# A change to a kernel

A Trainium2 kernel in Tile. Each change is traced through the code before it is run; then its result is given, and at the end why.

## The inputs

From the reference program:

~~~python
D_MODEL = 2048
BATCH = 1
SEQ = 256
DEPTH = 2
N_A_LAYERS = DEPTH // 2
N_B_LAYERS = DEPTH - N_A_LAYERS
SSM_EXPAND = 2
D_INNER = SSM_EXPAND * D_MODEL
SSM_HEAD_DIM = 64
SSM_HEADS = D_INNER // SSM_HEAD_DIM
SSM_GROUPS = 8
SSM_HEADS_PER_GROUP = SSM_HEADS // SSM_GROUPS
SSM_STATE = 128
CONV_K = 4
SSD_CHUNK = 256
CONV_DIM = D_INNER + 2 * SSM_GROUPS * SSM_STATE
A_IN_DIM = D_INNER + CONV_DIM + SSM_HEADS
GNORM_GROUPS = SSM_GROUPS
ATT_HEADS = 16
ATT_HEAD_DIM = D_MODEL // ATT_HEADS
ATT_WIDTH = ATT_HEADS * ATT_HEAD_DIM
B_IN_DIM = 2 * ATT_WIDTH
KV_DIM = 2 * ATT_WIDTH
MOBA_BLOCK = 256
MOBA_TOPK = 3
Q_CHUNK = 32
ROPE_THETA = 10000.0
EPS = 1e-5
kernel_name = "yoco_mamba2_moba_hybrid"
_drawn_inputs = setup_inputs
def setup_inputs(seed: int = 0) -> dict:
    key = jax.random.key(seed)
    ks = jax.random.split(key, 20)
    f32 = jnp.float32
    def nrm(k, shape, scale):
        return jax.random.normal(k, shape, f32) * scale
    def gain(k, shape):
        return 1.0 + 0.01 * jax.random.normal(k, shape, f32)
    dt = jnp.exp(jax.random.uniform(ks[5], (N_A_LAYERS, SSM_HEADS), f32)
                 * (math.log(0.1) - math.log(0.001)) + math.log(0.001))
    dt_bias = dt + jnp.log(-jnp.expm1(-dt))
    return {
        "x": jax.random.normal(ks[0], (BATCH, SEQ, D_MODEL), f32),
        "a_norm_g": gain(ks[1], (N_A_LAYERS, D_MODEL)),
        "a_w_in": nrm(ks[2], (N_A_LAYERS, D_MODEL, A_IN_DIM), D_MODEL ** -0.5),
        "a_conv_w": nrm(ks[3], (N_A_LAYERS, CONV_K, CONV_DIM), CONV_K ** -0.5),
        "a_conv_b": nrm(ks[4], (N_A_LAYERS, CONV_DIM), 0.01),
        "a_dt_bias": dt_bias,
        "a_A_log": jnp.log(jax.random.uniform(ks[6], (N_A_LAYERS, SSM_HEADS), f32, 1.0, 16.0)),
        "a_D": 1.0 + 0.1 * jax.random.normal(ks[7], (N_A_LAYERS, SSM_HEADS), f32),
        "a_gnorm_g": gain(ks[8], (N_A_LAYERS, D_INNER)),
        "a_w_out": nrm(ks[9], (N_A_LAYERS, D_INNER, D_MODEL), D_INNER ** -0.5),
        "kv_norm_g": gain(ks[10], (D_MODEL,)),
        "w_kv": nrm(ks[11], (D_MODEL, KV_DIM), D_MODEL ** -0.5),
        "b_norm_g": gain(ks[12], (N_B_LAYERS, D_MODEL)),
        "b_w_in": nrm(ks[13], (N_B_LAYERS, D_MODEL, B_IN_DIM), D_MODEL ** -0.5),
        "b_w_out": nrm(ks[14], (N_B_LAYERS, ATT_WIDTH, D_MODEL), ATT_WIDTH ** -0.5),
        "final_norm_g": gain(ks[15], (D_MODEL,)),
    }
def setup_inputs(seed=0):
    import zlib
    import numpy as np
    out = dict(_drawn_inputs(seed))
    spreads = {}
    factors = {'a_norm_g': 5.022,
     'a_conv_b': 5.757,
     'a_gnorm_g': 7.993,
     'kv_norm_g': 8.0,
     'b_norm_g': 8.0,
     'final_norm_g': 166.176,
     'a_D': 12.813}
    for name, (base, spread) in spreads.items():
        noise = np.random.default_rng([zlib.crc32(name.encode()), seed]).standard_normal(out[name].shape)
        drawn = base * np.exp(spread * noise) if base else spread * noise
        out[name] = __import__('jax').numpy.asarray(drawn.astype(out[name].dtype))
    for name, factor in factors.items():
        out[name] = (out[name] * factor).astype(out[name].dtype)
    return out
~~~

## The kernel

This version passes the check below. Parts that the changes do not touch are left out, as marked.

~~~python
import math
from contextlib import ExitStack
import concourse.bass as bass
import concourse.tile as tile
from concourse import mybir
from concourse._compat import with_exitstack
from concourse.masks import make_identity
F32 = mybir.dt.float32
F32R = mybir.dt.float32r
I32 = mybir.dt.int32
AF = mybir.ActivationFunctionType
OP = mybir.AluOpType
P = 128
L = 256
D = 2048
DI = 4096
CONV = 6144
NIN = 10304
G = 8
NH = 16
NEG = -1.0e30
EPS = 1e-5
RAW_BUFS = 4
HI_BUFS = 5
LOOK = 3
MAIN_BANKS = 4
LAG = 1500.0
MARGIN = 750.0
MARGIN_PE = 3000.0
ORDER = "B0 d0 C0 x0 z0 x1 z1 z3 x2 B1 z2 x3 o0 o1 C1 x4 o2 z4 x5 z5 o3 x6 z6 o10 x7 o11 o12 o21 z7 o23 o13 o22 o20 p0 p1 p2 p3".split()
LOAD = 4700.0
WRITE = 5000.0
READ = 7000.0
CALM = 7000.0
STREAM = "z7"
LULL = 1500.0
CROSS = 180.0
class Slots:
    def __init__(self, pool, sizes, banks=None):
        self.pool, self.banks, self.held = pool, banks, {}
        self.shape = {t: shape for t, (shape, _) in sizes.items()}
        self.idle = {t: list(range(n)) for t, (_, n) in sizes.items()}
    def free(self, tag):
        return len(self.idle[tag])
    def make(self, tag, i):
        return self.pool.tile(self.shape[tag], F32, name=tag, tag=f"{tag}{i}", bufs=1)
    def take(self, tag):
        assert self.idle[tag], tag
        i = self.idle[tag].pop(0)
        t = self.make(tag, i)
        self.held[t.tensor.name, t.offset] = tag, i
        if self.banks is not None:
            self.banks.add(t.tensor.name)
        return t
    def give(self, key):
        tag, i = self.held.pop(key)
        self.idle[tag].append(i)
class Parts(Slots):
    def __init__(self, pool, tag, place, shape, n):
        super().__init__(pool, {tag: (shape, n)})
        self.place, self.n, self.tile = place, n, None
    def make(self, tag, i):
        if self.tile is None:
            rows, *cols = self.shape[tag]
            self.tile = self.pool.tile([rows, self.n, *cols], F32, name=tag, tag=self.place)
        return self.tile[:, i]
class Clock:
    def __init__(self):
        self.writes, self.reads, self.last, self.banks = {}, {}, 0.0, set()
    def part(self, a):
        if a.tensor.name in self.banks:
            return a.tensor.name, 0, 0
        row = a.ap[0][0]
        first = a.offset % row if row else a.offset
        return a.tensor.name, first, first + sum(step * (n - 1) for step, n in a.ap[1:])
    def after(self, log, part, engine):
        name, lo, hi = part
        return max([end + (engine.latency if by is engine else CROSS) for x, y, end, by in log.get(name, ())
                    if x <= hi and y >= lo], default=0.0)
    def put(self, log, part, end, engine):
        name, lo, hi = part
        log[name] = [e for e in log.get(name, ()) if e[0] < lo or e[1] > hi][-7:] + [(lo, hi, end, engine)]
class Paced:
    def __init__(self, clock, engine, cost, latency):
        self.clock, self.engine, self.cost, self.latency, self.ns = clock, engine, cost, latency, 0.0
    def __getattr__(self, name):
        call = getattr(self.engine, name)
        def run(out, *args, **kw):
            c = self.clock
            ins = [c.part(a) for a in (*args, *kw.values()) if isinstance(a, bass.AP)]
            to = c.part(out)
            start = max([self.ns, c.after(c.writes, to, self), c.after(c.reads, to, self)]
                        + [c.after(c.writes, i, self) for i in ins])
            self.ns = c.last = start + self.cost(name, out, args, kw)
            c.put(c.writes, to, self.ns, self)
            for i in ins:
                c.put(c.reads, i, self.ns, self)
            return call(out, *args, **kw)
        return run
class Side:
    def __init__(self, clock, engines):
        self.gens, self.clock, self.engines = [], clock, engines
    def add(self, gen, ready=None):
        self.gens.append([gen, ready, self.clock.last])
    def advance(self, entry):
        gen, ready, _ = entry
        if ready is not None and not ready():
            return 0
        before = [e.ns for e in self.engines]
# ... lines 110 to 118 left out
    def some(self, most):
        PE = self.engines[0]
        for entry in list(self.gens):
            if most <= 0 or any(e.ns > PE.ns + LAG for e in self.engines):
                return
            if entry[2] <= PE.ns - (MARGIN_PE if getattr(entry[1], "pe", False) else MARGIN):
                most -= self.advance(entry)
    def step(self):
        return sum([self.advance(entry) for entry in list(self.gens)])
@with_exitstack
def trunk_kernel(ctx: ExitStack, tc: tile.TileContext, x, a_norm_g, a_w_in, a_conv_w, a_conv_b,
# ... lines 130 to 133 left out
    def is_ap(v):
        return isinstance(v, bass.AP)
    def pe_cost(name, out, args, kw):
        n = math.prod(out.shape[1:])
        if name == "transpose":
            return n / 1.2
        if kw["rhs"].dtype == F32R:
            return n / 2.4 + 13.5
        return 4 * n / 2.4 * (0.56 if out.shape[0] == 64 else 1.02)
    def act_cost(name, out, args, kw):
        fixed = 50.0 if args[0].tensor.name in clock.banks else 93.0
        return math.prod(out.shape[1:]) / 1.2 + fixed + 94.0 * sum(
            is_ap(kw.get(k)) for k in ("scale", "bias", "accum_out"))
    def dve_cost(name, out, args, kw):
        n = max(math.prod(a.shape[1:]) for a in (out, *filter(is_ap, args)))
        scalars = {"tensor_scalar": args[1:3], "scalar_tensor_tensor": args[1:2]}.get(name, ())
        return n / 0.96 + 69.0 + 60.0 * sum(map(is_ap, scalars))
    PE = Paced(clock, nc.tensor, pe_cost, 0.0)
    ACT = Paced(clock, nc.scalar, act_cost, 143.0)
    DVE = Paced(clock, nc.vector, dve_cost, 127.0)
    POOL, SP = nc.gpsimd, nc.sync
    def dram(t, offset, ap):
        return bass.AP(tensor=t.tensor, offset=t.offset + offset, ap=ap)
    const = ctx.enter_context(tc.tile_pool(name="const", bufs=1))
    big = ctx.enter_context(tc.tile_pool(name="big", bufs=1))
    wts = ctx.enter_context(tc.tile_pool(name="wts", bufs=RAW_BUFS))
    hbm = ctx.enter_context(tc.tile_pool(name="hbm", bufs=1, space=bass.MemoryType.DRAM))
    psum = ctx.enter_context(tc.tile_pool(name="psum", bufs=1, space=bass.MemoryType.PSUM))
    scratch = ExitStack()
    work = scratch.enter_context(tc.tile_pool(name="ssd", bufs=2, reuse_waits="tile"))
    S = [Slots(work, {"T": ([P, 512], 2), "u": ([P, 4, L], 1), "xs": ([P, 4, L], 4), "xd": ([P, 2, 512], 1),
                      "cb": ([P, 384], 4), "em": ([P, 2, 384], 4), "z": ([P, 1024], 1)})]
    banks = Slots(psum, {"s": ([P, 512], 8 - MAIN_BANKS)}, clock.banks)
    spare = Parts(big, "U", "y5", [P, 1024], 2)
    B = {}
    ctx.enter_context(tc.manual_schedule())
    side = Side(clock, [PE, ACT, DVE])
    def of(tag):
        return next(s for s in (banks, S[0], spare) if tag in s.shape)
    def can(*tags):
        def ready():
            return all(of(t).free(t) >= tags.count(t) for t in tags)
        ready.pe = "s" in tags
        return ready
    def take(tag):
        return of(tag).take(tag)
    freed = []
    def give(*tiles):
        for t in tiles:
            key = t.tensor.name, t.offset
            freed.append((next(s for s in (banks, S[0], spare) if key in s.held), key, clock.last))
    def settle(until):
        for f in [f for f in freed if f[2] <= until]:
            f[0].give(f[1])
            freed.remove(f)
    def force(until):
        settle(math.inf)
        hurry[0] = True
        while not until():
            assert side.step(), "side work waits for itself"
            settle(math.inf)
        hurry[0] = False
    def some(most):
        settle(PE.ns - MARGIN)
        side.some(most)
    def copied(t, begin=0.0, issue=700.0):
        copies[0] = max(PE.ns, copies[0], begin) + issue
        clock.put(clock.writes, clock.part(t), copies[0] + READ, POOL)
        return copies[0] + READ
    hurry = [False]
    quiet = [0.0]
    def lull(more=0.0):
        return hurry[0] or PE.ns >= quiet[0] + more
    def begun_now(begin=0.0):
        quiet[0] = max(PE.ns, quiet[0], begin) + LULL
    def make_room(tag):
        force(can(tag))
    blocks = []
    def block(w, ncols, col, ks, operand, form, evac, key):
        blocks.append(dict(w=w, ncols=ncols, col=col, ks=ks, operand=operand, form=form, evac=evac, key=key))
    units = []
    def lay_out():
        for b in blocks:
            ks = b["ks"][::16 if b["form"] == "dt" else 2]
            if b["form"] == "rows":
                units.extend([(b, k, None) for k in ks[:3]] + [(b, k, j) for j in (0, 1) for k in ks[3:]])
            else:
                units.extend((b, k, None) for k in ks)
        def late(first, n, m):
            i = next(i for i, u in enumerate(units) if u[0] is first)
            p, q = units[i:i + n], units[i + n:i + 2 * n]
            units[i:i + 2 * n] = p[:n - m] + q[:n - m] + p[n - m:] + q[n - m:]
        late(blocks[n_out], 4, 2)
        late(blocks[n_fin], 8, 2)
    RAW, HI, LO = {}, {}, {}
    loads, copies, ended = [0.0], [0.0], {}
    def load(u):
        if u >= len(units) or units[u][2] == 1:
            return
        b, k, _ = units[u]
        if b["form"] == "dt":
            t = wts.tile([P, 16, 64], F32, name="raw_dt", tag="raw")
            src = dram(b["w"], b["col"], [[b["ncols"], P], [P * b["ncols"], 16], [1, 64]])
        else:
            t = wts.tile([P, 2, 512], F32, name="raw", tag="raw")
            src = dram(b["w"], k * P * b["ncols"] + b["col"], [[b["ncols"], P], [P * b["ncols"], 2], [1, 512]])
        if u:
            SP.dma_start(t, src)
        else:
            for i in range(2):
                SP.dma_start(t[:, i, :], dram(b["w"], i * P * b["ncols"] + b["col"], [[b["ncols"], P], [1, 512]]))
        RAW[u] = t
        loads[0] = max(loads[0] + 1200.0, DVE.ns)
        clock.put(clock.writes, clock.part(t), loads[0] + LOAD, SP)
    def split(u):
        b, k, j = units[u]
        if j == 1:
            HI[u], LO[u] = HI.pop(("kept", k)), LO.pop(("kept", k))
            return lambda: None
        t = RAW.pop(u)
        if b["form"] == "dt":
            HI[u] = big.tile([P, 16, P], F32R, name="dtp", tag="y6")
            hi, lo = HI[u][:, :, :64], HI[u][:, :, 64:]
        else:
            hi = wts.tile([P, 2, 512], F32R, name="hi", tag="hi", bufs=HI_BUFS)
            lo = wts.tile([P, 2, 512], F32R, name="lo", tag="lo", bufs=HI_BUFS)
            HI[u], LO[u] = hi, lo
        if j == 0:
            HI["kept", k], LO["kept", k] = hi, lo
        ACT.ns = max(ACT.ns, ended.get(u - HI_BUFS, 0.0))
        if not u:
            def part(i):
                ACT.activation(hi[:, i, :], t[:, i, :], AF.Copy)
                DVE.tensor_sub(lo[:, i, :], t[:, i, :], hi[:, i, :].bitcast(F32))
            return part
        ACT.activation(hi, t, AF.Copy)
        return lambda: DVE.tensor_sub(lo, t, hi.bitcast(F32))
    accs = {}
    def bank(name):
        t = psum.tile([P, 512], F32, name=name, tag="mm", bufs=MAIN_BANKS)
        clock.banks.add(t.tensor.name)
        return t
    def products(u):
        b, k, row = units[u]
        acc = accs.setdefault(id(b), {})
        if b["form"] == "dt":
            ps, w = bank("ps_dt"), HI.pop(u)
            for i in range(16):
                PE.matmul(ps, lhsT=w[:, i, :], rhs=b["operand"](i), start=i == 0, stop=i == 15)
            b["evac"](ps)
            some(4)
            return
        hi, lo, k0, k1 = HI.pop(u), LO.pop(u), b["ks"][0], b["ks"][-1]
        last = k + 1 == k1
        rows = (0, 1) if row is None else (row,)
        for j in rows:
            if k == k0:
                acc[j] = bank("ps")
            for i in range(2):
                xo = b["operand"](k + i)
                first, end = k + i == k0, k + i == k1
                xh, xl = xo[:, j * P:(j + 1) * P], xo[:, L + j * P:L + (j + 1) * P]
                PE.matmul(acc[j], lhsT=xh, rhs=hi[:, i, :], start=first, stop=False)
                PE.matmul(acc[j], lhsT=xl, rhs=hi[:, i, :], start=False, stop=False)
                PE.matmul(acc[j], lhsT=xh, rhs=lo[:, i, :], start=False, stop=end)
                if not end:
                    some(2)
            if last:
                b["evac"](acc[j], j)
            if u < 8:
                next(prep, None)
            some(2)
    turned = [0]
    def turn(ps, t, rows=None):
        if rows is not None:
            ACT.activation(ps, ps, AF.Copy, scale=rows[:, t:t + 1])
        if t == 0:
            make_room("U")
            st["U"] = take("U")
            turned[0] += 1
            st["D"] = hbm.tile([L, 512], F32, name="turned", tag=f"D{turned[0] % 2}")
        make_room("T")
        T, U, D = take("T"), st["U"], st["D"]
        DVE.transpose(T.rearrange("p (q j l) -> p q j l", q=4, j=4), ps.rearrange("p (j q l) -> p q j l", q=4, j=4))
        SP.dma_start(D[t * P:(t + 1) * P, :], T)
        written = DVE.ns + WRITE
        freed.append((S[0], (T.tensor.name, T.offset), written))
        if t:
            for q in range(4):
                src = bass.AP(tensor=D.tensor, offset=D.offset + q * P, ap=[[512, 32], [32 * 512, 8], [1, P]])
                POOL.dma_start(U[32 * q:32 * q + 32].rearrange("p (b c) -> p b c", b=8), src)
            begun_now(written)
            return U, copied(U, written, 4 * 600.0)
        return U, None
    def by_channel(U):
        return U.rearrange("p (b j l) -> p j b l", b=8, j=4)
    def in_32s(a):
        return a.rearrange("p j (b l) -> p j b l", l=32)
    ga = const.tile([16, P], F32, name="ga", tag="c1")
    SP.dma_start(ga, dram(a_norm_g, 0, [[P, 16], [1, P]]))
    xl = [big.tile([P, D], F32, name=f"xl{t}", tag=f"y{4 + t}") for t in range(2)]
    xv = x[0].rearrange("(t p) d -> p t d", p=P)
    def load_x(h):
        for t in range(2):
            SP.dma_start(xl[t][:, h * 512:(h + 1) * 512], xv[:, t, h * 512:(h + 1) * 512])
    load_x(0)
    ident = const.tile([P, P], F32, name="ident")
    make_identity(nc, ident)
    em = take("em")
    vec = em[:112, 1, :P]
    row = 0
    for src, n in ((a_conv_b, 48), (a_gnorm_g, 32), (kv_norm_g, 16), (b_norm_g, 16)):
        POOL.dma_start(vec[row:row + n, :], dram(src, 0, [[P, n], [1, P]]))
        row += n
    cwr = em[:, 0, :256].rearrange("p (a b) -> p a b", a=2)[:96]
    POOL.dma_start(cwr, dram(a_conv_w, 0, [[P, 96], [96 * P, 2], [1, P]]))
    dta = const.tile([64, 2], F32, name="dta")
    POOL.dma_start(dta[:, 0:1], dram(a_dt_bias, 0, [[1, 64], [1, 1]]))
    POOL.dma_start(dta[:, 1:2], dram(a_A_log, 0, [[1, 64], [1, 1]]))
    dr = const.tile([32, 2], F32, name="dr")
    POOL.dma_start(dr, dram(a_D, 0, [[2, 32], [1, 2]]))
    tri = const.tile([P, 384], F32, name="tri", tag="c0")
    POOL.memset(tri, 1.0)
    for c in (0, 256):
        POOL.affine_select(out=tri[:, c:c + P], in_=tri[:, c:c + P], compare_op=OP.is_ge, fill=0.0, base=0,
                           pattern=[[1, P]], channel_multiplier=-1)
    def rsqrt(t, count):
        v, h, y, a = (t[:, i, :] for i in range(4))
        DVE.tensor_scalar(v, v, 1.0 / count, EPS, op0=OP.mult, op1=OP.add)
        if DVE.ns > PE.ns:
            yield
        DVE.tensor_scalar(y.bitcast(I32), v.bitcast(I32), 1, None, op0=OP.logical_shift_right)
        DVE.tensor_scalar(h, v, -0.5, None, op0=OP.mult)
        if DVE.ns > PE.ns:
            yield
        DVE.tensor_scalar(y.bitcast(I32), y.bitcast(I32), -1, 0x5F3759DF, op0=OP.mult, op1=OP.add)
        if DVE.ns > PE.ns:
            yield
        for _ in range(3):
            DVE.tensor_mul(a, y, y)
            if DVE.ns > PE.ns:
                yield
            DVE.tensor_mul(a, a, h)
            if DVE.ns > PE.ns:
                yield
            DVE.scalar_tensor_tensor(y, a, 1.5, y, op0=OP.add, op1=OP.mult)
            if DVE.ns > PE.ns:
                yield
    def root(t, count):
        v, h, y, a = (t[:, i, :] for i in range(4))
        DVE.tensor_scalar(v, v, 1.0 / count, EPS, op0=OP.mult, op1=OP.add)
        ACT.activation(h, v, AF.Sqrt)
        DVE.reciprocal(y, h)
        DVE.tensor_mul(a, y, y)
        DVE.tensor_mul(a, a, v)
        DVE.tensor_scalar(a, a, -0.5, 1.5, op0=OP.mult, op1=OP.add)
        DVE.tensor_mul(y, y, a)
    ones = const.tile([P, 2], F32, name="ones")
    DVE.memset(ones[:, 0:1], 1.0)
    ACT.activation(ones[:, 1:2], ones[:, 0:1], AF.Sqrt)
    ss = const.tile([P, 2, 4], F32, name="ss")
    early = big.tile([P, 2, 1024], F32, name="early", tag="y6")
    DVE.memset(early[:, 0, 512:512 + P], 1.0)
    warm = take("s")
    def warm_up():
        w = early[:, 0, 512:512 + P]
        PE.matmul(warm.rearrange("p (a c) -> p a c", a=4), lhsT=w, rhs=w[:, None, :].to_broadcast([P, 4, P]),
                  start=True, stop=True)
    warm_up()
    g_a = const.tile([P, 16], F32, name="g_a")
    pa = take("s")
    PE.transpose(pa[:, :16], ga, ident[:16, :16])
    ACT.activation(g_a, pa[:, :16], AF.Copy)
    banks.give((pa.tensor.name, pa.offset))
    warm_up()
    nt = const.tile([P, 4, 2], F32, name="r0")
    r0 = nt[:, 2, :]
    r0h = const.tile([P, 2], F32, name="r0h")
    def squares(h):
        ACT.activation(early[:, 0, :512], xl[0][:, h * 512:(h + 1) * 512], AF.Square, accum_out=ss[:, 0, h:h + 1])
        v = xl[1][:, h * 512:(h + 1) * 512]
        DVE.scalar_tensor_tensor(early[:, 1, :512], v, 1.0, v, op0=OP.mult, op1=OP.mult, accum_out=ss[:, 1, h:h + 1])
    def first_norm():
        DVE.tensor_reduce(nt[:, 0, :], ss, axis=mybir.AxisListType.X, op=OP.add)
        root(nt, D)
        DVE.tensor_scalar(r0h, r0, 0.5, None, op0=OP.mult)
    gv = const.tile([P, 112], F32, name="gv")
    cbias = const.tile([P, 48], F32, name="cbias")
    g_gn, g_kv, g_b = gv[:, 48:80], gv[:, 80:96], gv[:, 96:112]
    dw = em[:32, 1, P:2 * P].rearrange("p (a b) -> p a b", a=2)
    Dv = const.tile([P, 32], F32, name="Dv")
    cw = const.tile([P, 192], F32, name="cw")
    negA = const.tile([64, 1], F32, name="negA")
    def parameters():
        p = take("s")
        PE.transpose(p[:, 0:32], dw.rearrange("p a b -> p (a b)"), ident[:32, :32])
        PE.transpose(p[:, 128:224], cwr[:, 0, :], ident[:96, :96])
        PE.transpose(p[:, 224:320], cwr[:, 1, :], ident[:96, :96])
        PE.transpose(p[:, 320:432], vec, ident[:112, :112])
        ACT.activation(Dv, p[:, 0:32], AF.Copy)
        ACT.activation(cw, p[:, 128:320], AF.Copy, scale=0.5)
        ACT.activation(gv, p[:, 320:432], AF.Copy)
        give(p, em)
        DVE.tensor_scalar(cbias, gv[:, 0:48], 0.5, None, op0=OP.mult)
        ACT.activation(negA, dta[:, 1:2], AF.Exp)
        DVE.tensor_scalar(negA, negA, -1.0, None, op0=OP.mult)
    def operand(dst, v, gain):
        ACT.activation(dst[:, :L], v, AF.Copy, scale=gain)
        DVE.scalar_tensor_tensor(dst[:, L:], v, gain, dst[:, :L].bitcast(F32), op0=OP.mult, op1=OP.subtract)
    def operands(dst, v, n=L):
        ACT.activation(dst[:, :, :n], v, AF.Copy)
        DVE.tensor_sub(dst[:, :, n:], v, dst[:, :, :n].bitcast(F32))
    hT = big.tile([P, 16, 2 * L], F32R, name="hT", tag="op")
    yn = {}
    st = {}
    when = {}
    def h_gen():
        for k in range(16):
            p = take("s")[:, :L]
            for t in range(2):
                PE.transpose(p[:, t * P:(t + 1) * P], xl[t][:, k * P:(k + 1) * P], ident)
            operand(hT[:, k, :], p, g_a[:, k:k + 1])
            st["h", k] = True
            banks.give((p.tensor.name, p.offset))
            yield
    def dt_evac(ps):
        w = big.tile([P, 5, L], F32, name="dtw", tag="y7")
        v, t, t2 = (w[0:64, i, :] for i in range(3))
        ACT.activation(t, ps[0:64, L:], AF.Copy)
        DVE.tensor_copy(t2, ps[64:128, :L])
        DVE.tensor_add(v, ps[0:64, :L], t)
        DVE.tensor_add(v, v, t2)
        make_room("s")
        p = take("s")[:, :L]
        for i in range(2):
            PE.transpose(p[:, i * P:(i + 1) * P], r0[:, i:i + 1].to_broadcast([P, P]), ident)
        DVE.tensor_mul(v, v, p[0:64])
        give(p)
        DVE.tensor_scalar(v, v, dta[:, 0:1], None, op0=OP.add)
        side.add(dt_gen(w))
    def dt_gen(w):
        u, m, e, s, s2 = (w[0:64, i, :] for i in range(5))
        DVE.scalar_tensor_tensor(m, u, -1.0, u, op0=OP.mult, op1=OP.min)
        yield
        ACT.activation(e, m, AF.Exp)
        yield
        DVE.tensor_scalar(m, e, 2.0, None, op0=OP.add)
        DVE.reciprocal(s2, m)
        DVE.tensor_mul(s, e, s2)
        yield
        DVE.tensor_mul(s2, s, s)
        DVE.tensor_scalar(m, s2, 1.0 / 17, None, op0=OP.mult)
        for n in range(7, 0, -1):
            DVE.scalar_tensor_tensor(m, m, 1.0 / (2 * n + 1), s2, op0=OP.add, op1=OP.mult)
            if n % 2:
                yield
        DVE.scalar_tensor_tensor(m, m, 1.0, s, op0=OP.add, op1=OP.mult)
        DVE.tensor_scalar(e, u, 0.0, None, op0=OP.max)
        dt = s2
        DVE.scalar_tensor_tensor(dt, m, 2.0, e, op0=OP.mult, op1=OP.add)
        yield
        a, b = m, e
        DVE.tensor_scalar(b, dt, negA, None, op0=OP.mult)
        POOL.memset(u, 1.0)
        yield
        DVE.tensor_tensor_scan(a, u, b, 0.0, OP.mult, OP.add)
        yield
        AC = hbm.tile([64, L], F32, name="AC")
        POOL.dma_start(AC, a)
        st["AC"] = AC
        b = w[:, 2, :]
        DVE.tensor_copy(b[64:128, :], a)
        DVE.tensor_copy(b[0:64, :], dt)
        yield DVE.ns + 3000.0
        yield can("s")
        p = take("s")[:, :L].rearrange("p (t c) -> p t c", t=2)
        for t in range(2):
            PE.transpose(p[:, t, :], b[:, t * P:(t + 1) * P], ident)
        yield
        dal = const.tile([P, 2, P], F32, name="dal", tag="c1")
        ACT.activation(dal, p, AF.Copy)
        give(p)
        st["dal"] = dal
    def conv_gen(U, there, c, key, group=None):
        yield there
        yield can("u", "xs")
        u, v = take("u"), take("xs")
        ACT.activation(in_32s(u), by_channel(U), AF.Copy)
        give(U)
        yield
# ... lines 524 to 535 left out
        DVE.scalar_tensor_tensor(v, u, 1.0, v, op0=OP.add, op1=OP.mult)
# ... lines 537 to 541 left out
        U = u.rearrange("p j l -> p (j l)")
# ... lines 543 to 545 left out
        X = hbm.tile([P, 1024], F32, name="turned_x", tag=f"X{group % 2}")
        SP.dma_start(X, U)
        written = DVE.ns + WRITE
        for b in range(4):
            src = bass.AP(tensor=X.tensor, offset=X.offset + b * L, ap=[[1024, 32], [32 * 1024, 4], [1, L]])
            POOL.dma_start(U[32 * b:32 * b + 32].rearrange("p (a c) -> p a c", a=4), src)
        yield copied(U, written, 4 * 600.0)
# ... lines 553 to 561 left out
    def conv_evac(c, key, group=None):
        def evac(ps, t):
            U, there = turn(ps, t, r0)
            if t:
                side.add(conv_gen(U, there, c, key, group))
        return evac
    def cb_gen(q):
        B, C = st.pop(("B", q)), st.pop(("C", q))
# ... lines 570 to 580 left out
    def c_evac(q):
        base = conv_evac(40 + 4 * q, ("C", q))
        def evac(ps, t):
            base(ps, t)
            if t:
                side.add(cb_gen(q), lambda: ("B", q) in st and ("C", q) in st)
        return evac
    def em_gen(g, j):
        c = 4 * g + j
        E = take("em")
        AC = st["AC"]
        R = bass.AP(tensor=AC.tensor, offset=AC.offset + 2 * c * L, ap=[[0, P], [L, 2], [1, L]])
# ... lines 593 to 608 left out
    def y_gen(g):
# ... lines 610 to 613 left out
        Q = []
        for i in (0, 2):
            q = take("s").rearrange("p (j l) -> p j l", j=2)
            Q.append(q)
            for j in (i, i + 1):
                E = st.pop(("em", g, j))
# ... lines 620 to 641 left out
        st["n", g] = 4
        if g not in (1, 3):
            give(z)
    def norm_gen(g):
# ... lines 646 to 650 left out
        s = big.tile([P, 4, L], F32, name="squares", tag=f"y{g % 5}")
# ... lines 652 to 657 left out
        for t in range(2):
            PE.transpose(p[:, t, :], s[:, 0, t * P:(t + 1) * P], ident)
        yield
        v = const.tile([P, 4, 2], F32, name=f"nt{g % 2}")
# ... lines 662 to 667 left out
        R = take("s")[:, :L]
        for t in range(2):
            PE.transpose(R[:, t * P:(t + 1) * P], r[:, t:t + 1].to_broadcast([P, P]), ident)
        yield
        for j in range(4):
# ... lines 673 to 675 left out
        yn[g] = big.tile([P, 4, 2 * L], F32R, name=f"yn{g}", tag=f"y{g % 5}")
# ... lines 677 to 681 left out
    def z_gen(U, there, g):
        yield there
        if g in (1, 3):
            yield lambda: g == 1 or st.get(("n", 1)) == 4
            z = big.tile([P, 1024], F32, name=f"z{g}", tag="y4")
# ... lines 687 to 691 left out
        DVE.scalar_tensor_tensor(z, z, 1.0, U, op0=OP.add, op1=OP.mult)
        give(U)
        st["z", g] = z
    def z_evac(g):
        def evac(ps, t):
            U, there = turn(ps, t, r0h)
            if t:
                side.add(z_gen(U, there, g))
        return evac
    def x_evac(g):
        base = conv_evac(4 * g, ("xs", g), g)
        def evac(ps, t):
            base(ps, t)
            if not t:
                return
            for j in range(4):
                side.add(em_gen(g, j), lambda: "AC" in st and can("em")() and lull())
            side.add(y_gen(g))
            side.add(norm_gen(g), lambda: st.get(("n", g)) == 4)
        return evac
    def h_op(k):
        return hT[:, k, :]
    def open_b():
        force(lambda: not side.gens)
        scratch.close()
        p = scratch.enter_context(tc.tile_pool(name="att", bufs=2, reuse_waits="tile"))
# ... lines 718 to 720 left out
        B["x1T"] = [p.tile([P, 8, L], F32, name=f"x1T{i}", tag=f"V{i}", bufs=1) for i in range(2)]
        cs = p.tile([P, 2, L], F32, name="cs", bufs=1)
        POOL.dma_start(cs, rope_cs)
        B["cs"] = cs
        negm = const.tile([P, L], F32, name="negm", tag="c1")
# ... lines 726 to 729 left out
    def x1_load(t):
        for n in range(4):
            yield lambda: lull(LULL) and ("o", n) in st and can("T")()
            x1, w, c = B["x1"][t], take("T"), slice(n * 512, (n + 1) * 512)
            POOL.dma_start(w, xv[:, t, c])
            begun_now()
            yield copied(w)
            DVE.tensor_add(x1[:, c], x1[:, c], w)
            give(w)
            st["x1", t] = n
    def x1_gen(n):
        p, x1 = B["p"], B["x1"]
        for k in range(4 * n, 4 * n + 4):
            yield can("s")
            q = take("s")[:, :L]
            for t in range(2):
                PE.transpose(q[:, t * P:(t + 1) * P], x1[t][:, k * P:(k + 1) * P], ident)
            if k < 4 * n + 2:
                t = k - 4 * n
# ... lines 749 to 754 left out
            w = B["x1T"][k // 8][:, k % 8, :]
            ACT.activation(w, q, AF.Copy)
            give(q)
            operand(B["kvop"][:, k, :], w, g_kv[:, k:k + 1])
            st["kv", k] = True
    def out_evac(n, first, last):
        def evac(ps, t):
            if "x1" not in B:
                B["x1"] = [big.tile([P, D], F32, name=f"x1{i}", tag=f"y{7 - i}") for i in range(2)]
            v = B["x1"][t][:, n * 512:(n + 1) * 512]
            if first:
                ACT.activation(v, ps, AF.Copy)
                if t:
                    st["o", n] = True
# ... lines 769 to 771 left out
            DVE.tensor_add(v, ps, v)
            if t == 0 or not last:
                return
            if n == 0:
                B["kvop"] = big.tile([P, 16, 2 * L], F32R, name="kvop", tag="op")
            side.add(x1_gen(n))
            if n == 3:
                side.add(r1_gen())
                B["K"] = [big.tile([P, 8, L], F32, name=f"K{i}", tag=f"y{4 + i}") for i in range(2)]
        return evac
    def r1_gen():
        yield lambda: all(("squares", n, t) in st for n in range(4) for t in range(2))
        p = B["p"]
        r1 = p.tile([P, 4, 2], F32, name="r1", bufs=1)
# ... lines 786 to 789 left out
        r1h = p.tile([P, 2], F32, name="r1h", bufs=1)
        DVE.tensor_scalar(r1h, r1, 0.5, None, op0=OP.mult)
        B["r1h"] = r1h
        yield can("s")
        R = take("s")[:, :L]
        for t in range(2):
            PE.transpose(R[:, t * P:(t + 1) * P], r1[:, t:t + 1].to_broadcast([P, P]), ident)
        yield
        rB = const.tile([P, L], F32, name="rB", tag="c0")
        ACT.activation(rB, R, AF.Copy)
        give(R)
        yield
        csr = p.tile([P, 2, L], F32, name="csr", bufs=1)
        DVE.tensor_mul(csr, B["cs"], rB[:, None, :].to_broadcast([P, 2, L]))
        B["csr"] = csr
        bop = [big.tile([P, 4, 2 * L], F32R, name=f"bop{i}", tag=f"y{i}") for i in range(4)]
# ... lines 806 to 814 left out
        B["V"] = [p.tile([P, 2, 1024], F32, name=f"V{i}", tag=f"V{i}", bufs=1) for i in range(2)]
# ... lines 816 to 833 left out
    def rope(dst, u, cs):
        tmp = take("T")
        t, dst = in_32s(tmp.rearrange("p (h l) -> p h l", h=2)), in_32s(dst)
        cos, sin = (in_32s(cs[:, i:i + 1, :]).to_broadcast([P, 2, 8, 32]) for i in range(2))
        DVE.tensor_mul(t[0:64], u[64:128], sin[64:128])
        DVE.tensor_mul(t[64:128], u[0:64], sin[0:64])
        DVE.tensor_mul(dst, u, cos)
        DVE.tensor_add(dst, dst, t)
        give(tmp)
    class Half:
        def __init__(self, U, i, left):
            self.U, self.heads, self.left = U, by_channel(U)[:, 2 * i:2 * i + 2], left
        def read(self):
            self.left[0] -= 1
            if not self.left[0]:
                give(self.U)
    def two(U):
        left = [2]
        return [Half(U, i, left) for i in range(2)]
    def k_evac(n):
        def gen(half, there, h):
            yield there
            yield can("T")
            rope(B["K"][h // 8][:, h % 8:h % 8 + 2, :], half.heads, B["csr"])
            half.read()
            st["k", h] = True
        def evac(ps, t):
            U, there = turn(ps, t)
            if t:
                for i, half in enumerate(two(U)):
                    side.add(gen(half, there, 4 * n + 2 * i), lambda: "csr" in B)
        return evac
    def v_evac(n):
        def evac(ps, t):
            if "V" not in B:
                force(lambda: "V" in B)
            ACT.activation(B["V"][n // 2][:, t, n % 2 * 512:(n % 2 + 1) * 512], ps, AF.Copy,
                           scale=B["r1h"][:, t:t + 1])
            if n == 3 and t:
                B["oop"] = big.tile([P, 16, 2 * L], F32R, name="oop", tag="op")
        return evac
    scale = float(P) ** -0.5
    def att_gen(half, there, h0):
# ... lines 877 to 913 left out
        W = take("PT")
        DVE.transpose(W.rearrange("p e l -> p (e l)").rearrange("p (b k l) -> p k b l", b=4, k=6),
                      E.rearrange("p e (k b l) -> p (e k) b l", k=3, b=4))
        X = hbm.tile([P, 768], F32, name="turned_E", tag=f"E{h0 // 2 % 2}")
        SP.dma_start(X, W.rearrange("p e l -> p (e l)"))
        written = DVE.ns + WRITE
        freed.append((S[0], (W.tensor.name, W.offset), written))
        for b in range(4):
            src = bass.AP(tensor=X.tensor, offset=X.offset + b * 192, ap=[[768, 32], [32 * 768, 4], [1, 192]])
            POOL.dma_start(E[32 * b:32 * b + 32].rearrange("p e l -> p (e l)").rearrange("p (a c) -> p a c", a=4), src)
        yield copied(E, written, 4 * 600.0)
        Wk = E.rearrange("p e l -> p (e l)").rearrange("p (a e k l) -> p e k a l", a=4, e=2, k=3)
        give(m)
        yield can("s")
        o = take("s").rearrange("p (e l) -> p e l", e=2)
        for e in range(2):
            PE.matmul(o[:, e, :].rearrange("p (k a l) -> p k a l", k=2, a=4), lhsT=Vh[e][:, 0, :], rhs=Wk[:, e, 0:2],
                      start=True, stop=False)
            PE.matmul(o[:, e, P:L].rearrange("p (a l) -> p a l", a=4), lhsT=Vh[e][:, 1, :], rhs=Wk[:, e, 2],
                      start=False, stop=True)
        give(E)
        yield
        if ("gate", h0) not in st:
            yield can("q")
            z = take("q")
            ACT.activation(z, o, AF.Copy)
            give(o)
            o = z
            yield lambda: ("gate", h0) in st
        gate = st.pop(("gate", h0))
        DVE.tensor_mul(gate.heads, in_32s(o), gate.heads)
        give(o)
        yield
        operands(in_32s(B["oop"][:, h0:h0 + 2, :]), gate.heads, 8)
        gate.read()
        st["op", h0] = st["op", h0 + 1] = True
    def q_evac(n):
        def evac(ps, t):
            U, there = turn(ps, t)
            if t:
                for i, half in enumerate(two(U)):
                    side.add(att_gen(half, there, 4 * n + 2 * i))
        return evac
    def gate_gen(U, there, n):
        yield there
        for c in (slice(0, 512), slice(512, 1024)):
            yield can("T")
            th = take("T")
            ACT.activation(th, U[:, c], AF.Tanh, scale=0.5)
            yield
            DVE.scalar_tensor_tensor(U[:, c], th, 1.0, U[:, c], op0=OP.add, op1=OP.mult)
            give(th)
        for i, half in enumerate(two(U)):
            st["gate", 4 * n + 2 * i] = half
    def zb_evac(n):
        def evac(ps, t):
            U, there = turn(ps, t)
            if t:
                side.add(gate_gen(U, there, n))
        return evac
    def b_op(k):
        return B["bop"][k // 4][:, k % 4, :]
    for n in range(4):
        block(w_kv, 2 * D, 512 * n, range(16), lambda k: B["kvop"][:, k, :], "x", k_evac(n), "kv")
    for n in range(4):
        block(w_kv, 2 * D, D + 512 * n, range(16), lambda k: B["kvop"][:, k, :], "x", v_evac(n), "kv")
    for kind, n in ("z0", "q0", "q1", "q2", "z1", "q3", "z2", "z3"):
        n = int(n)
        if kind == "q":
            block(b_w_in, 2 * D, 512 * n, range(16), b_op, "x", q_evac(n), "b")
        else:
            block(b_w_in, 2 * D, D + 512 * n, range(16), b_op, "x", zb_evac(n), "b")
    def fin_add(n, t, ps):
        v = B["x1"][t][:, n * 512:(n + 1) * 512]
        DVE.tensor_add(v, ps, v)
        make_room("T")
        s = take("T")
        ACT.activation(s, v, AF.Square, accum_out=ss[:, t, n:n + 1])
        give(s)
        return v
    def fin_evac(n):
        def evac(ps, t):
            if n == 1 and t == 0:
                ACT.activation(ones[:, 1:2], ones[:, 0:1], AF.Sqrt)
            if n == 0 and t == 0:
                B["gf"] = big.tile([P, D], F32, name="gf", tag="y0")
                POOL.dma_start(B["gf"], dram(final_norm_g, 0, [[0, P], [1, D]]))
            v = fin_add(n, t, ps)
            DVE.tensor_mul(v, v, B["gf"][:, n * 512:(n + 1) * 512])
        return evac
    def fin_part():
        p = B["p"].tile([P, 2], F32, name="part", bufs=1)
        DVE.tensor_reduce(p, ss[:, :, 0:3], axis=mybir.AxisListType.X, op=OP.add)
        DVE.tensor_scalar(p, p, 1.0 / D, EPS, op0=OP.mult, op1=OP.add)
        B["part"] = p
    def last_evac(ps, t):
        if t == 0:
            fin_part()
        o, gf = B["x1"][t], B["gf"]
        v, v2 = o[:, 1536:1792], o[:, 1792:]
        DVE.tensor_add(v, ps[:, :256], v)
        DVE.tensor_add(v2, ps[:, 256:], v2)
        make_room("T")
        sq, w = take("T"), B["p"].tile([P, 7], F32, name="sfin", bufs=2)
        s, s2, b, m, h, y, a = (w[:, i:i + 1] for i in range(7))
        ACT.activation(sq[:, :256], v, AF.Square, accum_out=s)
        DVE.scalar_tensor_tensor(sq[:, 256:], v2, 1.0, v2, op0=OP.mult, op1=OP.mult, accum_out=s2)
        give(sq)
        DVE.scalar_tensor_tensor(b, s2, 1.0 / D, B["part"][:, t:t + 1], op0=OP.mult, op1=OP.add)
        ACT.activation(y, s, AF.Sqrt, bias=b, scale=1.0 / D)
        DVE.scalar_tensor_tensor(m, s, 1.0 / D, b, op0=OP.mult, op1=OP.add)
        DVE.tensor_scalar(h, m, -0.5, None, op0=OP.mult)
        DVE.reciprocal(y, y)
        DVE.scalar_tensor_tensor(a, y, h, y, op0=OP.mult, op1=OP.mult)
        DVE.scalar_tensor_tensor(y, a, 1.5, y, op0=OP.add, op1=OP.mult)
        for engine, c, e in ((DVE, 0, 256), (ACT, 256, 1024), (DVE, 1024, 1536), (None, 1536, 2048)):
            if engine is ACT:
                ACT.activation(o[:, c:e], o[:, c:e], AF.Copy, scale=y)
            elif engine is DVE:
                DVE.tensor_scalar(o[:, c:e], o[:, c:e], y, None, op0=OP.mult)
            else:
                DVE.scalar_tensor_tensor(o[:, c:e], o[:, c:e], y, gf[:, c:e], op0=OP.mult, op1=OP.mult)
            SP.dma_start(dram(out, t * P * D + c, [[D, P], [1, e - c]]), o[:, c:e])
    n_fin = len(blocks)
    for n in range(4):
        block(b_w_out, D, 512 * n, range(16), lambda k: B["oop"][:, k, :], "rows" if n == 3 else "x",
              last_evac if n == 3 else fin_evac(n), "op")
    names = {id(blocks[i]): name for i, name in names.items()}
    lay_out()
    first_p = next(i for i, u in enumerate(units) if u[0] is blocks[n_out])
    prep = h_gen()
    for h in range(1, 3):
        load(2 * h - 2)
        load(2 * h - 1)
        load_x(h)
    part = split(0)
    for i in range(2):
        next(prep)
        if not i:
            warm_up()
        part(i)
    next(prep)
    banks.give((warm.tensor.name, warm.offset))
    load(4)
    begun = 1
    for u in range(len(units)):
        while begun <= min(u + (1 if u < 7 else u - 5 if u < 7 + LOOK else LOOK), len(units) - 1):
            split(begun)()
            load(begun + RAW_BUFS)
            if begun == 1:
                load_x(3)
            begun += 1
        if u in (1, 3, 5, 6):
            squares(u // 2)
        if u == 7:
            first_norm()
        if u == 2:
            DVE.tensor_copy(dw, dr[:, :, None].to_broadcast([32, 2, 64]))
        if u == 7:
            parameters()
        b, k, _ = units[u]
        need = b["key"], k + (15 if b["form"] == "dt" else 1)
        if need not in st:
            force(lambda: need in st)
        if u == first_p + 4:
            open_b()
        products(u)
        ended[u] = PE.ns
        if k + 2 > b["ks"][-1]:
            st["done", names.get(id(b))] = True
    scratch.close()
_INS = ['x', 'a_norm_g', 'a_w_in', 'a_conv_w', 'a_conv_b', 'a_dt_bias', 'a_A_log', 'a_D', 'a_gnorm_g', 'a_w_out',
        'kv_norm_g', 'w_kv', 'b_norm_g', 'b_w_in', 'b_w_out', 'final_norm_g']
_OUTS = [((1, 256, 2048), 'float32')]
def _rope_table():
    import numpy as _np
    f = _np.float32
    inv = f(10000.0) ** (-_np.arange(0, 128, 2, dtype=f) / f(128))
    ang = _np.arange(256, dtype=f)[:, None] * inv[None, :]
    cos, sin = _np.cos(ang).T, _np.sin(ang).T
    return _np.ascontiguousarray(_np.stack([_np.concatenate([cos, cos]), _np.concatenate([sin, -sin])], axis=1),
                                 dtype=f)
def kernel(**inputs):
    import numpy as _np
    import concourse.bacc as _bacc
    import concourse.tile as _tile
    from concourse import mybir as _mybir
    from concourse.bass_utils import run_bass_kernel_spmd as _run
    nc = _bacc.Bacc("TRN2", target_bir_lowering=False, num_devices=1)
    arrays, args = {}, []
    named = [(name, _np.ascontiguousarray(inputs[name])) for name in _INS] + [("rope_cs", _rope_table())]
    for name, a in named:
        arrays[f"in_{name}_dram"] = a
        args.append(nc.dram_tensor(f"in_{name}_dram", a.shape, _mybir.dt.from_np(a.dtype), kind="ExternalInput").ap())
    for i, (shape, dtype) in enumerate(_OUTS):
        dt = _mybir.dt.from_np(_np.dtype(dtype))
        args.append(nc.dram_tensor(f"out_{i}_dram", shape, dt, kind="ExternalOutput").ap())
    with _tile.TileContext(nc) as tc:
        trunk_kernel(tc, *args)
    r = _run(nc, [arrays], core_ids=[0])
    got = tuple(r.results[0][f"out_{i}_dram"] for i in range(len(_OUTS)))
    return got[0]
~~~

## The check

Each version is built for the chip and then run in the instruction-level simulator with its race detector on. The run must end, and the outputs must be finite and agree with the reference within bounds. A version can fail by a data race, a semaphore race, a deadlock, NaN or inf, wrong values, a read of memory that it has not written, or a refusal by the build. The simulator fills memory that was never written with NaN and refuses most reads of bytes that still belong to an earlier tile. Tile gives a tile its slot at its first write; tiles of one tag take their slots in the order in which the code first writes them, while other ready work may be reordered; a deadlock over slots is found when the kernel is built.

## Change 1, to the kernel above

~~~diff
--- before.py
+++ after.py
@@ -242,6 +242,8 @@
         else:
             for i in range(2):
                 SP.dma_start(t[:, i, :], dram(b["w"], i * P * b["ncols"] + b["col"], [[b["ncols"], P], [1, 512]]))
+                if not i:
+                    SP.dma_start(ga, dram(a_norm_g, 0, [[P, 16], [1, P]]))
         RAW[u] = t
         loads[0] = max(loads[0] + 1200.0, DVE.ns)
         clock.put(clock.writes, clock.part(t), loads[0] + LOAD, SP)
@@ -330,13 +332,12 @@
     def in_32s(a):
         return a.rearrange("p j (b l) -> p j b l", l=32)
     ga = const.tile([16, P], F32, name="ga", tag="c1")
-    SP.dma_start(ga, dram(a_norm_g, 0, [[P, 16], [1, P]]))
     xl = [big.tile([P, D], F32, name=f"xl{t}", tag=f"y{4 + t}") for t in range(2)]
     xv = x[0].rearrange("(t p) d -> p t d", p=P)
-    def load_x(h):
+    def load_x(lo, hi):
         for t in range(2):
-            SP.dma_start(xl[t][:, h * 512:(h + 1) * 512], xv[:, t, h * 512:(h + 1) * 512])
-    load_x(0)
+            SP.dma_start(xl[t][:, lo:hi], xv[:, t, lo:hi])
+    load_x(0, 256)
     ident = const.tile([P, P], F32, name="ident")
     make_identity(nc, ident)
     em = take("em")
@@ -400,12 +401,8 @@
         PE.matmul(warm.rearrange("p (a c) -> p a c", a=4), lhsT=w, rhs=w[:, None, :].to_broadcast([P, 4, P]),
                   start=True, stop=True)
     warm_up()
+    warm_up()
     g_a = const.tile([P, 16], F32, name="g_a")
-    pa = take("s")
-    PE.transpose(pa[:, :16], ga, ident[:16, :16])
-    ACT.activation(g_a, pa[:, :16], AF.Copy)
-    banks.give((pa.tensor.name, pa.offset))
-    warm_up()
     nt = const.tile([P, 4, 2], F32, name="r0")
     r0 = nt[:, 2, :]
     r0h = const.tile([P, 2], F32, name="r0h")
@@ -1026,7 +1023,7 @@
         DVE.reciprocal(y, y)
         DVE.scalar_tensor_tensor(a, y, h, y, op0=OP.mult, op1=OP.mult)
         DVE.scalar_tensor_tensor(y, a, 1.5, y, op0=OP.add, op1=OP.mult)
-        for engine, c, e in ((DVE, 0, 256), (ACT, 256, 1024), (DVE, 1024, 1536), (None, 1536, 2048)):
+        for engine, c, e in ((DVE, 0, 512), (ACT, 512, 1024), (DVE, 1024, 1536), (None, 1536, 2048)):
             if engine is ACT:
                 ACT.activation(o[:, c:e], o[:, c:e], AF.Copy, scale=y)
             elif engine is DVE:
@@ -1042,10 +1039,17 @@
     lay_out()
     first_p = next(i for i, u in enumerate(units) if u[0] is blocks[n_out])
     prep = h_gen()
-    for h in range(1, 3):
-        load(2 * h - 2)
-        load(2 * h - 1)
-        load_x(h)
+    load(0)
+    pa = take("s")
+    PE.transpose(pa[:, :16], ga, ident[:16, :16])
+    ACT.activation(g_a, pa[:, :16], AF.Copy)
+    banks.give((pa.tensor.name, pa.offset))
+    load_x(256, 512)
+    load(1)
+    load_x(512, 1024)
+    load(2)
+    load(3)
+    load_x(1024, 1536)
     part = split(0)
     for i in range(2):
         next(prep)
@@ -1061,7 +1065,7 @@
             split(begun)()
             load(begun + RAW_BUFS)
             if begun == 1:
-                load_x(3)
+                load_x(1536, 2048)
             begun += 1
         if u in (1, 3, 5, 6):
             squares(u // 2)
~~~

### Trace

1. The diff, hunk by hunk:
   - `load`, branch `u == 0`: between the two half loads of the first raw tile, SP issues the load of `ga` ([16, 128], const tag c1).
   - Set-up: the old `ga` load goes. `load_x(h)` becomes `load_x(lo, hi)` on `xl[0]`, `xl[1]` (tags y4, y5), with a first call of (0, 256).
   - Warm-up: two `warm_up()` calls stand together. The `pa` transpose and the `g_a` copy leave this place.
   - `last_evac`: the segment bounds become 0/512/1024/1536/2048.
   - Before the main loop: `load(0)`, the `pa`/`g_a` block, then x and weight loads in explicit order.
   - Main loop at `begun == 1`: `load_x(1536, 2048)`.

2. Does `load` see `ga`? It is a nested function and `ga` is a local of `trunk_kernel`, bound by `ga = const.tile([16, P], ...)`. The first call, `load(0)`, runs long after that line, so the name resolves. `if u:` sends only unit 0 to the else branch. `load(0)` is called once; later calls are 1, 2, 3, 4 and `begun + RAW_BUFS` from 5 up. Inside the branch, `if not i` holds for i = 0 only, so `ga` is loaded exactly once.

3. Is `ga` written before it is read? The new order is `load(0)`, then `pa = take("s")`, then `PE.transpose(pa[:, :16], ga, ident[:16, :16])`. The write precedes the read in program order, and Tile derives the DMA-to-PE wait from the tile's access history. The skill's DMA page says queue order is not completion order, so that semaphore is what counts; it belongs to the `ga` DMA itself. The 16 x 128 source pattern is unchanged and fills all of `ga`.

4. Does tag c1 still get its tiles in order? The printed users are `ga`, then `dal` in `dt_gen`, then `negm` in `open_b`. `dal` is written only after the dt block has run inside the main loop. `ga`'s first write moved later but stays before that loop, and its one read is before the loop as well. The order ga, dal, negm holds.

5. PSUM banks for tag s: the idle list begins [0, 1, 2, 3]. `warm` takes 0. The removed block took 1 and returned it, leaving [2, 3, 1]. The moved block also takes 1 and returns it, and nothing in between takes an s bank. The list is again [2, 3, 1] before the first `next(prep)`: k = 0 takes 2, k = 1 takes 3, k = 2 takes 1. The tile on bank 1 for k = 2 must follow the ACT read of `pa`. They share tag s1 with bufs=1, so the release of `pa` depends on that read and closes it.

6. Two adjacent warm-up matmuls: each writes the whole `warm` tile, 512 fp32 = one 2 KiB bank, with `start=True, stop=True`. Both are TensorE instructions. The skill's tensor engine page says MATMULs start and complete in program order. No row-tile split exists at K = 128. Both read `early[:, 0, 512:640]`, set by the DVE memset before them; `squares` writes only columns 0:512 of `early`. `warm` is never read as a result, and its bank is given back after the third `next(prep)`, as before.

7. Is `g_a` ready for its readers? `operand(hT[:, k, :], p, g_a[:, k:k + 1])` in `h_gen` is its printed reader. The first `next(prep)` comes after `part = split(0)`, which comes after the `g_a` activation. ACT writes it and both ACT and DVE read it; Tile tracks both dependencies. All 16 columns come from `pa[:, :16]`.

8. Coverage of `xl`: the calls are 0:256, 256:512, 512:1024, 1024:1536 and 1536:2048, with no gap or overlap, each for t = 0 and 1.
   - k = 0 reads 0:128 and k = 1 reads 128:256: first call.
   - k = 2 reads 256:384: loaded before the loop.
   - Unit 0 then advances `prep` twice: k = 3 (384:512) and k = 4 (512:640), loaded.
   - A middle trip, unit 3, reaches k = 9 and 10, columns 1152:1408: loaded.
   - Before `products(0)`, the while loop runs `begun` = 1 and so issues 1536:2048. k = 12, the first reader of those columns, comes in unit 4.
   - k = 15 comes in unit 6.

9. `squares`: u = 1 reads 0:512, now two DMAs per tile instead of one. Does the reader wait for both? The access history holds both writes, and each overlaps the read range, so both completions are required. u = 3, 5 and 6 read 512:1024, 1024:1536 and 1536:2048, all issued by then. Every old call form `load_x(h)` in the printed text has been replaced.

10. Can the new SP order block itself? SP now issues: x halves (2 DMAs), raw half 0, `ga`, raw half 1, x 256:512, raw 1, x 512:1024, raw 2, raw 3, x 1024:1536. The four raw tiles use the four slots of `RAW_BUFS`, `xl` has fresh slots, and `ga` is fresh. None waits for a slot. The PE transpose waits only for `ga` and `ident`; neither depends on PE. Raw tile 4 is loaded after `part(0)` and `part(1)` are issued, as before.

11. Could the pacing model choose another side order, and so a slot cycle? Two warm-ups and a transpose cost PE the same total. ACT's model time after `g_a` rises by about one warm-up, 4 x 512 / 2.4 x 1.02 = 870 ns. But `part(0)` waits for raw 0 at 1200 + 4700 = 5900 ns, plus `CROSS`, which absorbs that rise. `loads[0]` uses `DVE.ns`, which the moved block never touched. Side work therefore sees practically the same clock. `advance` is partly left out, so this rests on the printed cost model.

12. Final segments: `o` columns 0:1536 were multiplied by `gf` in `fin_evac(0..2)`, and 1536:2048 takes `gf` in the last form. The new split gives DVE 0:512 and ACT 512:1024, both scaled by `y` alone, which is right for both ranges. Each store sends the same `c:e` range just scaled, and the four stores cover 0:2048 once. Both operands are SBUF fp32 with a [P, 1] scalar, legal for both engines. `y` is final before all four, and ACT's wait on the DVE write is tracked.

13. Weighing: no fault was found. The riskiest new access is the PE read of `ga`, whose load now hides inside `load(0)`; the line `load(0)` directly before `pa = take("s")` closes it. Second is the `xl` read of k = 2, closed by `load_x(256, 512)` before `split(0)`. What remains is a small shift of the pacing model. The forecast is that the version passes.

Verdict before the run: it passes the check (chance of passing: 94 in 100).

### Result

The version passed the check. It also gave the right result on a Trainium2 chip.

## Why change 1 passed

A near version produced NaN or inf:

~~~text
NonfiniteError: s_109 has 2048 nan elements, 100%
~~~

From that version to this one:

~~~diff
--- before.py
+++ after.py
@@ -404,8 +404,4 @@
     warm_up()
     g_a = const.tile([P, 16], F32, name="g_a")
-    pa = take("s")
-    PE.transpose(pa[:, :16], ga, ident[:16, :16])
-    ACT.activation(g_a, pa[:, :16], AF.Copy)
-    banks.give((pa.tensor.name, pa.offset))
     nt = const.tile([P, 4, 2], F32, name="r0")
     r0 = nt[:, 2, :]
@@ -1045,4 +1041,8 @@
     prep = h_gen()
     load(0)
+    pa = take("s")
+    PE.transpose(pa[:, :16], ga, ident[:16, :16])
+    ACT.activation(g_a, pa[:, :16], AF.Copy)
+    banks.give((pa.tensor.name, pa.offset))
     load_x(256, 512)
     load(1)
~~~

The change moves the only write of `ga` into `load`, which runs when `load(0)` is called. The weakest place is therefore `PE.transpose(pa[:, :16], ga, ident[:16, :16])`. It stays right because `load(0)` stands before `pa = take("s")`: the DMA into `ga` is first in program order, so Tile sees a read after a write and adds the wait.

The near version keeps the same four `pa` lines just before `nt = const.tile(...)`, while `load(0)` comes only after `prep = h_gen()`. The transpose there reads `ga` before any write. Tile can order a read only after writes already in the code, so the later DMA is a write after that read and supplies nothing. The simulator fills unwritten memory with NaN. `s_109` with 2048 NaN elements fits `pa[:, :16]`, 128 x 16 = 2048, from a tile of tag `s`. The message does not name `ga`, so that pairing is likely, though the differing lines leave no other source in view. In the kernel before the change, `SP.dma_start(ga, ...)` directly after the tile's creation gave the same protection.

The deciding rule, write before read in program order, comes from the code and the check's NaN fill.

The trace in hindsight. The forecast was right. Step 3 decided it: `load(0)` writes `ga` before the transpose, and step 13 names that read as the riskiest access. The recount agrees: bank list [2, 3, 1], 4 x 512 / 2.4 x 1.02 = about 870 ns, 1200 + 4700 = 5900 ns, and column 1536 first read at k = 12 in unit 4. Step 11 rests on the printed cost model with `advance` partly left out; the pass settles that the shifted model time led to no slot deadlock in this build. The correct chip result shows no harm from the moved DMAs in that run.

To carry over. When a tile's only load is moved inside a helper, find the helper's first call and check that every reader of the tile stands after that call in program order, since Tile cannot make a read wait for a write traced later.
